# A change to a kernel

A Trainium2 kernel in raw Bass. Each change is traced through the code before it is run; then its result is given, and at the end why.

## The inputs

From the reference program:

~~~python
D_MODEL = 1024
BATCH = 1
SEQ = 512
DEPTH = 1
DEC_BATCH = 8
DEC_SEQ = 4
PAST_LEN = 4096
PAGE_SIZE = 128
RET_HEADS = 4
RET_QK_DIM = D_MODEL // 8
RET_V_DIM = D_MODEL // 4
RET_CHUNK = 128
RET_THETA = 10000.0
RET_QK = RET_HEADS * RET_QK_DIM
RET_V = RET_HEADS * RET_V_DIM
ATT_GROUPS = ((128, 1), (512, 4), (2048, 16))
N_GROUPS = 3
ATT_HEADS = 4
ATT_HEAD_DIM = 64
ROPE_DIM = ATT_HEAD_DIM // 4
ROPE_THETA = 500000.0
BAND_BLOCK = 128
ATT_W = N_GROUPS * ATT_HEADS * ATT_HEAD_DIM
ATT_OUT = ATT_HEADS * ATT_HEAD_DIM
D_FF = 2816
CONV_W = 3
EPS = 1e-6
IN_WIDTHS = (RET_QK, RET_QK, RET_V, RET_V, ATT_W, ATT_W, ATT_W, D_MODEL, D_MODEL)
D_IN = 2 * RET_QK + 2 * RET_V + 3 * ATT_W + 2 * D_MODEL
kernel_name = 'hybrid_retention_dilated_attn_convffn_step'
F32 = jnp.float32
_drawn_inputs = setup_inputs
def setup_inputs(seed: int = 0) -> dict:
    key = jax.random.key(seed)
    ks = jax.random.split(key, 24)
    nrm = jax.random.normal
    L = DEPTH
    def gain(k):
        return 1.0 + 0.02 * nrm(k, (L, D_MODEL), F32)
    def win_len(w):
        return min(w, PAST_LEN)
    return {
        'x_prompt': nrm(ks[0], (BATCH, SEQ, D_MODEL), F32),
        'x_sample': nrm(ks[1], (DEC_BATCH, DEC_SEQ, D_MODEL), F32),
        'cache_kv_g0': nrm(ks[2], (L, DEC_BATCH, win_len(ATT_GROUPS[0][0]), 2, ATT_HEADS, ATT_HEAD_DIM), F32),
        'cache_kv_g1': nrm(ks[3], (L, DEC_BATCH, win_len(ATT_GROUPS[1][0]), 2, ATT_HEADS, ATT_HEAD_DIM), F32),
        'cache_kv_g2': nrm(ks[4], (L, DEC_BATCH, win_len(ATT_GROUPS[2][0]), 2, ATT_HEADS, ATT_HEAD_DIM), F32),
        'state_ret': 0.5 * nrm(ks[5], (L, DEC_BATCH, RET_HEADS, RET_QK_DIM, RET_V_DIM), F32),
        'state_conv': nrm(ks[6], (L, DEC_BATCH, CONV_W - 1, 2 * D_FF), F32),
        'norm_mix_pre': gain(ks[7]),
        'w_in': nrm(ks[8], (L, D_MODEL, D_IN), F32) * D_MODEL ** -0.5,
        'w_branch_ret': nrm(ks[9], (L, RET_V, D_MODEL), F32) * RET_V ** -0.5,
        'w_branch_attn': nrm(ks[10], (L, ATT_OUT, D_MODEL), F32) * ATT_OUT ** -0.5,
        'w_out': nrm(ks[11], (L, D_MODEL, D_MODEL), F32) * D_MODEL ** -0.5,
        'norm_mix_post': gain(ks[12]),
        'norm_ffn_pre': gain(ks[13]),
        'w_ffn_up': nrm(ks[14], (L, D_MODEL, 2 * D_FF), F32) * D_MODEL ** -0.5,
        'conv_w': nrm(ks[15], (L, CONV_W, 2 * D_FF), F32) * CONV_W ** -0.5,
        'conv_b': 0.02 * nrm(ks[16], (L, 2 * D_FF), F32),
        'w_ffn_down': nrm(ks[17], (L, D_FF, D_MODEL), F32) * D_FF ** -0.5,
        'norm_ffn_post': gain(ks[18]),
    }
def setup_inputs(seed=0):
    import zlib
    import numpy as np
    out = dict(_drawn_inputs(seed))
    spreads = {}
    factors = {'norm_mix_post': 3.51, 'norm_ffn_pre': 2.754, 'conv_b': 3.427, 'norm_ffn_post': 5.004}
    for name, (base, spread) in spreads.items():
        noise = np.random.default_rng([zlib.crc32(name.encode()), seed]).standard_normal(out[name].shape)
        drawn = base * np.exp(spread * noise) if base else spread * noise
        out[name] = __import__('jax').numpy.asarray(drawn.astype(out[name].dtype))
    for name, factor in factors.items():
        out[name] = (out[name] * factor).astype(out[name].dtype)
    return out
~~~

## The kernel

This version passes the check below. Parts that the changes do not touch are left out, as marked.

~~~python
import itertools
import math
from contextlib import ExitStack
import numpy as np
import concourse.bass as bass
from concourse import mybir
D = 1024
KT = D // 128
SEQ = 512
NB = 8
DT = 4
TS = NB * DT
NTOK = SEQ + TS
# ... lines 14 to 17 left out
GROUPS = ((128, 1), (512, 4), (2048, 16))
NG, AH, HD = 3, 4, 64
# ... lines 20 to 24 left out
S_RET, S_ATT, S_RG, S_GB, S_GA, S_BA = 0, 16, 34, 42, 58, 66
# ... lines 26 to 30 left out
BLOCKS = ([(S_RET + 4 * n, 4, 2, 512) for n in range(4)] + [(S_ATT + 4 * n, 4, 2, 512) for n in range(4)]
# ... lines 32 to 37 left out
ROOTS = {key: n + 1 for n, key in enumerate((("m", 0), ("m", 1), ("h", 0), ("h", 1), ("m", 2), ("h", 2), ("m", 3), ("h", 3), ("m", 4), ("h", 4)))}
HEAD_COLS = {0: slice(0, 128), 1: slice(128, 256), 4: slice(256, 288), 2: slice(288, 416), 3: slice(416, 544)}
UP_HALVES = ((0, 288), (288, 256))
def rows(i):
    return 128 if i < 4 else TS
def cols(i):
    return slice(128 * i, 128 * i + rows(i))
def band_blocks(qb):
    return range(max(qb - 1, 0), qb + 1)
def score_width(qb):
# ... lines 48 to 54 stand in the diff
assert sum(PIECES_RG) + sum(PIECES_GB) == 48
def psum_uses():
    order = []
    for i in range(TILES):
        for half in range(2):
            order.append((("x", i, half), 5 + (2 * i + half) % 3))
    turned = lambda b: [(("t", b, i), 5 + i % 3) for i in range(TILES)]
    order += turned(BLK_RQ) + turned(BLK_RK)
    for c in range(4):
# ... lines 64 to 79 left out
    order += [(("st",), 4), (("sn",), 5), (("o", 7), 4), (("sp",), 6), (("spn",), 4), (("sv",), 7), (("so",), 5)]
    order += [(("ba", n, half), 5 + (2 * n + half) % 3) for n in range(KT) for half in range(2)]
    order.append((("os",), 5))
    for p, i in enumerate(NORM_ORDER):
# ... lines 84 to 87 left out
    for key, bank in order:
        out[key] = (bank, seen.get(bank, 0))
        seen[bank] = seen.get(bank, 0) + 1
# ... lines 91 to 93 left out
SPLIT_NO = {k: n for n, k in enumerate(SPLIT_KEYS)}
CA_FIELDS = (("ident", 128), ("acos", TILES * 16), ("asin", TILES * 16), ("amask", MASK_AT[4]), ("ms0", 128), ("mnew", NG * 32), ("hsel", 4))
CR_FIELDS = (("rcos", TILES * 64), ("rsin", TILES * 128), ("decT", RH * 128), ("qdec", RH * 128), ("kdec", RH),
             ("decTs", RH * 32), ("qdecs", RH * 32), ("kdecs", RH), ("kown", NB))
# ... lines 98 to 105 left out
def constant_tables():
# ... lines 107 to 114 left out
    pos[4, :TS] = PAST + np.arange(TS) % DT
# ... lines 116 to 127 left out
    for qb in range(4):
# ... lines 129 to 131 left out
        at_ = 4 * q + r
        masks += [np.where(j >= at_ if kb < qb else j <= at_, 0.0, NEG) for kb in band_blocks(qb)]
# ... lines 134 to 155 left out
    put(cr, CR_AT, "kown", (np.arange(3 * TS) % TS // 4)[:, None] == np.arange(NB)[None])
# ... lines 157 to 160 left out
GAMMA_STEP = [float(x) for x in np.exp(log_decay() * DT)]
def build_layer(nc, a, o):
    F, R = mybir.dt.float32, mybir.dt.float32r
# ... lines 164 to 166 left out
    def sb(name, at, shape, dt=F):
        return nc.alloc_sbuf_tensor_at(name, shape, dt, offset=base + 4 * at)
    T1h = sb("T1h", 0, [128, KT, NTOK], R)
    T1l = sb("T1l", 4352, [128, KT, NTOK], R)
    T1s = sb("T1s", 8704, [128, KT, TS])
    assert 8704 + KT * TS <= 8960
# ... lines 173 to 179 left out
    STAT = CONVP + 8 * FT
# ... lines 181 to 189 left out
    assert CR_N <= 2304
    X = (STAT + 144 + 7) // 8 * 8
    ATT = X + 17168
    SCR = ATT + 10368
    END = (229368 - base) // 4
    assert SCR + 7936 <= END, (SCR, END)
    cr_t = sb("cr", X, [128, CR_N])
    QT = X + 2304
# ... lines 198 to 200 left out
    V0 = QT + 6912
    vt = sb("v", V0, [128, 4, D])
    vs = sb("v_s", V0 + 4096, [128, D])
    RBq = sb("rope_q", V0 + 5120, [128, TILES, 512])
    assert V0 + 7680 <= ATT
    aqT = sb("aqT", ATT, [128, 6, NTOK])
    akT = sb("akT", ATT + 3264, [128, 6, NTOK])
    av = sb("av", ATT + 6528, [128, 4, 768])
    avs = sb("av_s", ATT + 9600, [128, 768])
    xin = sb("xin", ATT, [128, TILES, D])
    gpre = sb("gpre", ATT + 5120, [128, D])
    xn = sb("xn", ATT + 6144, [128, 2, D])
    junk = sb("junk", ATT + 8192, [128, D])
    rjunk = sb("rjunk", 8960, [128, DV])
    at = SCR
# ... lines 216 to 225 left out
    qm = sb("qm", at, [128, 2, NB, 32]); at += 512
    km = sb("km", at, [128, NB, 128], R); at += 1024
    PTs = sb("PTs", at, [128, RH, 32]); at += 128
    assert at <= END, (at, END)
    rTh = sb("rTh", X, [128, KT, NTOK], R)
    rTl = sb("rTl", X + 4352, [128, KT, NTOK], R)
    assert X + 8704 <= V0
    oT = (sb("oT0", SCR + 5760, [128, 4, NTOK]), sb("oT1", SCR, [128, 4, NTOK]))
    assert SCR + 5760 + 4 * NTOK <= END
    gt = sb("gt", V0 + 5120, [128, 4, NTOK])
    assert V0 + 5120 + 4 * NTOK <= V0 + 7680
    mixr = sb("mixr", V0, [128, KT, NTOK])
    gexp = sb("gexp", V0 + 5120, [128, NTOK])
    at = SCR
    sc = sb("sc", at, [128, 2, 512]); at += 1024
    pT = sb("pT", at, [128, 2, 512]); at += 1024
    qbc = [sb(f"qbc{n}", SCR + 2176 + 512 * n, [128, 2, 256]) for n in range(3)]
    assert 4 * NTOK <= 2176 and 2176 + 1536 <= 3840
    at = SCR + 3840
    kvk = sb("kvk", at, [128, 3, 2, 256]); at += 1536
    sTk = sb("sTk", at, [128, NG, 128]); at += 384
    aoh = sb("aoh", at, [128, 2, NTOK], R); at += 2 * NTOK
    aol = sb("aol", at, [128, 2, NTOK], R); at += 2 * NTOK
# ... lines 249 to 256 stand in the diff
    pad1 = sb("pad1", at, [128, 2, 1024]); at += 2048
    pnew = sb("pnew", at, [128, NG, 128]); at += 384
    qbd = [sb(f"qbd{g}", place, [128, 2, 128]) for g, place in enumerate((8704, 8960, V0 + 7424))]
    assert V0 + 5120 + 4 * NTOK <= V0 + 7424
    osel = sb("osel", at, [128, 4, HD]); at += 256
    orow = sb("orow", at, [128, HD]); at += 64
    aosf = sb("aosf", at, [128, 2, 32]); at += 64
    assert at <= SCR + 3840
    MT = ATT
    mTh = sb("mTh", MT, [128, KT, NTOK], R)
    mTl = sb("mTl", MT + 4352, [128, KT, NTOK], R)
    mTs = sb("mTs", MT + 8704, [128, KT, TS])
    mtmp = sb("mtmp", SCR, [128, 3, NTOK])
    xo = sb("xo", X, [128, TILES, D])
    xr = sb("xr", X + 5120, [128, TILES, D])
    gpost = sb("gpost", X + 10240, [128, D])
    gffn = sb("gffn", X + 11264, [128, D])
    tmpn = sb("tmpn", SCR + 1200, [128, 2, D])
    hn = sb("hn", SCR + 3248, [128, 2, D])
    njunk = sb("njunk", SCR + 5296, [128, D])
    out_split = [sb(f"out_split{n}", 2 * SLOT * n, [128, 2, SLOT], R) for n in range(4)]
    apart_hi = {S_OUT + 4: sb("apart_hi0", ATT + 9216, [128, SLOT], R), S_OUT + 6: sb("apart_hi1", X + 12288, [128, SLOT], R),
                S_OUT + 7: sb("apart_hi2", X + 13312, [128, SLOT], R)}
    apart_lo = {S_OUT + 4: sb("apart_lo0", SCR + 6912, [128, SLOT], R), S_OUT + 6: sb("apart_lo1", X + 14336, [128, SLOT], R),
                S_OUT + 7: sb("apart_lo2", X + 15360, [128, SLOT], R)}
    assert SCR + 6912 + SLOT <= END and ATT + 9216 + SLOT <= SCR
    fTh = sb("fTh", X + 5120, [128, FT * NTOK], R)
    fTl = sb("fTl", X + 17088, [128, FT * NTOK], R)
    fTs = sb("fTs", X + 29056, [128, FT * TS])
    U0 = X + 30464
    UW = 2 + SEQ + NB * 6
# ... lines 288 to 292 left out
    assert U0 + 3376 + 68 * FT <= END
# ... lines 294 to 297 left out
    assert U0 + 2048 <= U0 + 6 * UW
# ... lines 299 to 308 left out
    def sem(name):
        return ctx.enter_context(nc.semaphore(name))
    w_raw = [sem(f"w_raw{n}") for n in range(2)]
    w_hi, w_lo, w_used, w_seen = sem("w_hi"), sem("w_lo"), sem("w_used"), sem("w_seen")
    b_full = sem("b_full")
    b_free = [sem(f"b_free{i}") for i in range(TILES)]
    a_free = [sem(f"a_free{n}") for n in range(2)]
# ... lines 316 to 323 left out
    act_step, dve_step, pool_step = sem("act_step"), sem("dve_step"), sem("pool_step")
# ... lines 325 to 330 left out
    s1_out = [sem(f"s1_out{n}") for n in range(4)]
    on_sq, rt_ready, os_first = sem("on_sq"), sem("rt_ready"), sem("os_first")
    o_ready = sem("o_ready")
    e_ready, r_ready, r_hi, r_lo = sem("e_ready"), sem("r_ready"), sem("r_hi"), sem("r_lo")
    k_out, av_out = sem("k_out"), sem("av_out")
    qs_out = sem("qs_out")
    state_out_done = sem("state_out_done")
    windows_moved = sem("windows_moved")
# ... lines 339 to 345 stand in the diff
    s_max, s_exp, o_row, os_hi, os_lo = (sem(n) for n in ("s_max", "s_exp", "o_row", "os_hi", "os_lo"))
    branch_done = sem("branch_done")
    mix_sum, mix_hi, mix_lo = sem("mix_sum"), sem("mix_hi"), sem("mix_lo")
    n_sq, n_rt, x2_ready, h_ready = sem("n_sq"), sem("n_rt"), sem("x2_ready"), sem("h_ready")
    u_evac = [sem(f"u_evac{n}") for n in range(2)]
    conv_done, tail_done, head_ready, conv_tap = sem("conv_done"), sem("tail_done"), sem("head_ready"), sem("conv_tap")
    gelu_done, f_done, f_hi, f_lo = sem("gelu_done"), sem("f_done"), sem("f_hi"), sem("f_lo")
    half_sq, half_bias, x_scaled = sem("half_sq"), sem("half_bias"), sem("x_scaled")
# ... lines 354 to 373 left out
    w_dram, kv_dram = a["weights"], [a[f"cache_kv_g{g}"] for g in range(NG)]
# ... lines 375 to 379 left out
    def _(sp):
# ... lines 381 to 401 left out
        def move(g, b, piece, pieces):
            n = (GROUPS[g][0] - DT) * 512 // pieces
            inner = {0: 1, 1: 1, 2: 7}[g]
            flat = lambda t: t[0, bass.ds(b, 1)].rearrange("a w c h d -> (a w c h d)")
            cut = lambda t, at_: flat(t)[at_ + n * piece:at_ + n * piece + n].rearrange("(e r c) -> e r c", e=16, r=inner)
            sp.dma_start(cut(o[f"s_kv_g{g}"], 0), cut(kv_dram[g], DT * 512)).then_inc(windows_moved, 16)
        def load_beside_moves(first, b0):
            with sp.Fori(0, NB // 2) as it:
                for e in range(5):
                    load(it * 10 + (first + 2 * e))
# ... lines 412 to 421 left out
        load_beside_moves(S_UP + 2, NB // 2)
        with sp.Fori(0, (NSLOT - S_UP - 42) // 2) as it:
            load(it * 2 + (S_UP + 42))
        sp.wait_ge(k_out, 16 * (NG + 2))
        sp.wait_ge(av_out, 16 * (NG + 1))
        for g in range(NG):
            W = GROUPS[g][0]
            for which in range(2):
                sp.dma_start(o[f"s_kv_g{g}"][0, :, W - DT:W, which].rearrange("b t h d -> b t (h d)"),
                             new_kv_dram[:, which, 256 * g:256 * g + 256].rearrange("(b t) n -> b t n", b=NB)
                             ).then_inc(windows_moved, 16)
        sp.wait_ge(windows_moved, 16 * (NB * (8 + 2 + 1) + 2 * NG))
        for p, i in enumerate(LAST_ORDER):
# ... lines 435 to 441 left out
    def _(pool):
# ... lines 443 to 464 left out
        def store_prompt(which, g, prompt, signal):
            order = "(p n) h d -> p n (h d)" if which and g else "(n p) h d -> p n (h d)"
            dst = o[f"p_kv_g{g}"][0, 0, :, which].rearrange(order, p=128)
            pool.dma_start(dst, prompt[:, 4 - min(GROUPS[g][0], SEQ) // 128:4]).then_inc(signal, 16)
        pool.wait_ge(w_used, 2)
# ... lines 470 to 474 left out
        for c in range(4):
# ... lines 476 to 493 left out
            nc.gpsimd.tensor_tensor(km[0:3 * TS], ks3[0:3 * TS].bitcast(F).unsqueeze(1).broadcast_to([3 * TS, NB, 128]),
                                    crv("kown")[0:3 * TS].unsqueeze(2).broadcast_to([3 * TS, NB, 128]), ALU.mult
                                    ).then_inc(km_ready, 1)
            if c >= 1:
# ... lines 498 to 500 left out
                elif c == 2:
# ... lines 502 to 518 left out
        for g in range(NG):
            store_prompt(1, g, av[:, 0:4, 256 * g:256 * g + 256], av_out)
        pool.dma_start(new_kv_dram[:, 1, :], avs[0:TS, :]).then_inc(av_out, 16)
# ... lines 522 to 524 left out
        def load_piece(n):
            b, g, t = n // 6, n // 2 % NG, 2 * (n % 2)
            if n >= 3:
                pool.wait_ge(s_step, n - 2)
            if g == 0:
                pool.dma_start(kvk[:, n % 3, 0, :], kv_dram[0][0, b, :, 0].rearrange("n h d -> n (h d)")
                               ).then_inc(kk_in[n % 3], 16)
            else:
                src = kv_dram[g][0, b].rearrange("(n r) c h d -> n r c (h d)", r=GROUPS[g][1])[:, t:t + 2, 0]
# ... lines 534 to 537 left out
        pool.wait_ge(k_out, 16 * (NG + 2))
        for n in range(3):
            load_piece(n)
        for g in range(NG):
            last = nc.gpsimd.memset(qbd[g][:], 0.0)
        step(last)
        for g in range(NG):
            for hp in range(2):
                for par in range(2):
                    dst = qbd[g][64 * par:64 * par + 64, hp, :].rearrange("p (n h) -> p n h", h=4)[:, :, 2 * hp + par]
                    last = nc.gpsimd.tensor_copy(dst, aqT[64 * par:64 * par + 64, 2 * g + hp, SEQ:NTOK])
# ... lines 549 to 576 stand in the diff
            r = rows(i)
            pool.dma_start(xr[0:r, i, :], a["x_prompt"][0, 128 * i:128 * i + 128, :] if i < 4 else
                           a["x_sample"].rearrange("b t d -> (b t) d")).then_inc(x_again[i], 16)
        pool.wait_ge(w_raw[1], 16 * ((S_OUT + 5) // 2 + 1))
        load_residual(4)
        pool.dma_start(gpost[:], a["norm_mix_post"].broadcast_to([128, D])).then_inc(g2_in, 16)
        pool.wait_ge(w_raw[0], 16 * ((S_OUT + 6) // 2 + 1))
        load_residual(0)
        pool.dma_start(gffn[:], a["norm_ffn_pre"].broadcast_to([128, D])).then_inc(g2_in, 16)
        for i in (1, 2, 3):
            load_residual(i)
        pool.wait_ge(w_used, S_UP)
# ... lines 589 to 613 left out
        pool.wait_ge(k_out, 16 * (NG + 2))
        pool.wait_ge(av_out, 16 * (NG + 1))
# ... lines 616 to 618 left out
    def _(act):
# ... lines 620 to 624 left out
        def w_split(s):
            act.wait_ge(w_raw[s % 2], 16 * (s // 2 + 1))
            if S_OUT <= s <= S_OUT + 4:
                act.wait_ge(w_used, S_BA)
            elif s in (S_OUT + 5, S_UP):
                act.wait_ge(w_used, S_BA + (1 if s == S_UP else 2))
            elif s in (S_OUT + 6, S_OUT + 7):
                act.wait_ge(mix_sum, KT)
            elif s >= 2:
                act.wait_ge(w_used, s - 1)
# ... lines 635 to 644 left out
        def tile_end(bi, i):
            if i == 3:
                act.wait_ge(w_used, sum(BLOCKS[bi][:2]))
            else:
                act.wait_ge(b_full, 4 * bi + (2, 3, 4, 0, 1)[i])
        def sample_rows(b, width, dst, scales):
            quarter = width // 4
            ends, at_ = [], 0
            for w, scale in scales:
                at_ += w
                ends.append((at_, scale))
# ... lines 656 to 660 left out
        def evac_block(bi, dst, sample_dst, scales):
            tile_end(bi, 4)
            sample_rows(P[4], BLOCKS[bi][3], sample_dst, scales).then_inc(b_free[4], 1)
            for i in range(4):
                tile_end(bi, i)
                at_ = 0
                for w, scale in scales:
                    ins = nc.scalar.activation(dst(i)[:, at_:at_ + w], P[i][:, at_:at_ + w], ACT.Copy, scale=scale)
                    at_ += w
                ins.then_inc(b_free[i], 1)
        def turn_evac(bi):
            for i in range(TILES):
# ... lines 673 to 677 left out
                elif bi == BLK_RK:
                    parts = ((kT, 0, 0, 4),)
                elif bi == BLK_AQ:
                    parts = ((aqT, 0, 0, 4),)
                elif bi == BLK_AQK:
# ... lines 683 to 702 left out
        def roots(bi, x, junk_, at_, squared, rooted):
            act.wait_ge(half_bias, 2)
            for p, i in enumerate(LAST_ORDER):
# ... lines 706 to 712 left out
                nc.scalar.activation(junk_[0:r, 0:512], src, ACT.Square, accum_out=ss_n[0:r, at_ + i:at_ + i + 1]
                                     ).then_inc(squared, 1)
                act.wait_ge(squared, p + 1)
                nc.scalar.activation(rt_n[0:r, at_ + i:at_ + i + 1], ss_n[0:r, at_ + i:at_ + i + 1], ACT.Sqrt, scale=1.0 / D,
# ... lines 717 to 719 left out
        for i in range(TILES + 1):
# ... lines 721 to 729 left out
            if i:
                for half in range(2):
                    split_evac(("x", i - 1, half), T1h, T1s, 4 * half, i - 1)
            if i == 2:
                w_split(1)
        dests = {
# ... lines 736 to 739 left out
            BLK_AQ: (lambda i: RBq[:, i, :], ((512, HD ** -0.5),)),
            BLK_AQK: (lambda i: RBq[:, i, :], ((256, HD ** -0.5), (256, 1.0))),
# ... lines 742 to 780 left out
        for bi in range(BLK_OUT):
            first, n = BLOCKS[bi][:2]
            for s in range(n - 1):
                w_split(first + s + 2)
# ... lines 785 to 809 left out
            w_split(first + n + 1)
# ... lines 811 to 823 left out
        act.wait_ge(k_out, 16 * (NG + 2))
        for s in range(8):
# ... lines 826 to 830 left out
            act.wait_ge(w_used, S_RG + s + 1)
# ... lines 832 to 862 left out
        for s in range(16):
# ... lines 864 to 868 left out
            elif n:
                attended_hi(n - 1)
            w_split(S_GB + s + 2)
            if s % 2 == 0:
                act.wait_ge(w_used, S_GB + s + 1)
                if n:
                    act.wait_ge(a_free[1], 4 + n)
                nc.scalar.activation(gexp[:, 0:HALF], P[0][:, 0:HALF], ACT.Tanh, scale=0.5)
                nc.scalar.activation(gexp[:, HALF:NTOK], P[1][:, 0:HALF], ACT.Tanh, scale=0.5).then_inc(a_free[0], 1)
        def sample_exp():
            act.wait_ge(s_max, 1)
            nc.scalar.activation(srow[:], srow[:], ACT.Exp, bias=nm[:, 0:1], accum_out=den[:, 0:1]).then_inc(s_exp, 1)
        def sample_turned():
# ... lines 882 to 884 left out
            nc.scalar.activation(pad0[:].rearrange("p (q r) -> p q r", q=4)[:, :, 0:16], q4[:, :, 0:16], ACT.Copy)
            nc.scalar.activation(pad0[:].rearrange("p (q r) -> p q r", q=4)[:, :, 48:64], q4[:, :, 16:32], ACT.Copy)
            for g in range(2):
                src = b[:, 128 * (g + 1):128 * (g + 2)].rearrange("p (q j h) -> p q j h", q=4, j=8)
                dst = pad1[:, g, :].rearrange("p (q r) -> p q r", q=4)
# ... lines 890 to 894 left out
        def sample_attended():
            b = filled(act, ("so",))
            src = b[0:HD, 0:128].rearrange("p (n h) -> p n h", h=4)
            for h in range(AH):
                last = nc.scalar.activation(aosf[64 * (h % 2):64 * (h % 2) + 64, h // 2, :], src[:, :, h], ACT.Copy)
            last.then_inc(bank_free[USES[("so",)][0]], 1)
            emptied(act, ("so",))
            nc.scalar.activation(aoh[:, :, SEQ:NTOK], aosf[:], ACT.Copy).then_inc(os_hi, 1)
        for n in range(KT):
            if n == 0:
# ... lines 905 to 917 stand in the diff
            nc.scalar.activation(mTs[:, n, :], mtmp[:, n % 3, SEQ:NTOK], ACT.Copy, scale=0.5).then_inc(mix_hi, 1)
        for n in range(KT):
            if n in (1, 3, 5, 7):
                w_split(S_OUT + n // 2)
            if n:
                mix_high(n - 1)
        mix_high(KT - 1)
        def out_evac(i):
# ... lines 926 to 978 left out
        def hidden_hi(p):
            for half in range(2):
                split_evac(("h2", NORM_ORDER[p], half), T1h, None, 4 * half, NORM_ORDER[p])
# ... lines 982 to 997 left out
        def columns(at, n, j):
            q, t1 = n % 2, 2 * n + j + 1
            act.wait_ge(w_used, at * 2 + (S_UP + t1))
# ... lines 1001 to 1012 left out
        def product_hi(at, n):
# ... lines 1014 to 1016 left out
            place = (lambda x, w: bass.ds(x, w)) if not isinstance(at, int) else (lambda x, w: slice(x, x + w))
            nc.scalar.activation(fTh[:, place(at_f, SEQ)], cb[:, 0, 0:SEQ], ACT.Copy)
            nc.scalar.activation(fTh[:, place(at_f + SEQ, TS)].rearrange("p (b t) -> p b t", t=4), samp, ACT.Copy)
            nc.scalar.activation(fTs[:, place(at_s, TS)].rearrange("p (b t) -> p b t", t=4), samp, ACT.Copy
# ... lines 1021 to 1037 left out
        first, n = BLOCKS[BLK_DN][:2]
        for s in range(2 * n):
# ... lines 1040 to 1046 left out
            if first + s + 2 < NSLOT:
                w_split(first + s + 2)
        roots(BLK_DN + 1, fo, fjunk, 10, y_sq, y_rt)
    @block.tensor
    def _(pe):
        mm = nc.tensor.matmul
# ... lines 1053 to 1057 left out
        def turn(key, srcs, n, m=128):
            b, full = open_bank(key)
            for k, src in enumerate(srcs):
                last = nc.tensor.transpose(b[0:m, k * n:(k + 1) * n], src, ident[0:n, 0:n])
            last.then_inc(full, 1)
        def b_block(bi, Th, Tl, Ts, between=None, ready=None, operand=None, tail=1, ahead=0):
            first, n, per, w = BLOCKS[bi]
            quarter = w // 4
            def part(i, k, slot, kk):
# ... lines 1067 to 1074 left out
                one = mm(P[i][:, 0:w], xh, Wh, start=st, stop=False)
                mm(P[i][:, 0:w], xh, Wl, start=False, stop=False)
                return one, mm(P[i][:, 0:w], xl, Wh, start=False, stop=sp_)
            def sample_part(s):
                slot = first + s
# ... lines 1080 to 1088 left out
                for kk in range(per):
                    k = s * per + kk
                    for j in range(4):
                        at_ = kk * w + quarter * j
                        made.append(mm(P[4][32 * j:32 * j + TS, 0:quarter], Ts(k), wraw[:, slot % 2, at_:at_ + quarter],
# ... lines 1094 to 1096 left out
            for s in range(n):
                slot = first + s
# ... lines 1099 to 1130 left out
                if late:
                    made = [one for both in pair for one in sample_part(both)]
                    made[0].then_inc(w_used, 1)
                    made[-1].then_inc(w_seen, len(pair))
                else:
                    if pair:
                        ones[0].then_inc(w_seen, len(pair) + (ahead if s + 2 >= n else 0))
                    last.then_inc(w_used, tail if s == n - 1 else 1)
# ... lines 1139 to 1141 left out
        def a_tile(slot, Th, Tl, kt, banks, mid=None, w0=0):
            for half in range(2):
                if half and mid:
                    mid()
                dst = P[banks + half][:, 0:HALF]
                c = slice(HALF * half, HALF * half + HALF)
                for k in range(kt):
                    cut = slice(w0 + 128 * k, w0 + 128 * k + 128)
                    Wh, Wl = whi[:, slot % 2, cut], wlo[:, slot % 2, cut]
                    mm(dst, Wh, Th[:, k, c], start=k == 0, stop=False)
                    mm(dst, Wh, Tl[:, k, c], start=False, stop=False)
                    last = mm(dst, Wl, Th[:, k, c], start=False, stop=k == kt - 1)
            return last
        pe.wait_ge(ident_in, 16)
        def turn_wide(key, src, i, par):
            for half in range(2):
                turn((key, i, half), [src[0:rows(i), par, 128 * k:128 * k + 128] for k in range(4 * half, 4 * half + 4)],
# ... lines 1159 to 1162 left out
        T1 = (lambda k, c: T1h[:, k, c], lambda k, c: T1l[:, k, c], lambda k: T1s[:, k, :])
        T1_by_class = (lambda k, c: T1h[:, k, c.start // 128:SEQ:4], lambda k, c: T1l[:, k, c.start // 128:SEQ:4], T1[2])
        def turn_block(bi):
            src = RBk if bi == BLK_RK else RBq
            for i in range(TILES):
                pe.wait_ge(rope_done, 5 * ROPE_BLOCKS.index(bi) + i + 1)
                turn(("t", bi, i), [src[0:rows(i), i, 128 * k:128 * k + 128] for k in range(4)], rows(i))
        def scores(c):
# ... lines 1171 to 1174 left out
            for h in range(RH):
                last = mm(b[:, 128 * h:128 * h + 128], kT[:, h, cols(c)], qT[:, h, cols(c)], start=True, stop=True)
            last.then_inc(full, 1)
            if c == 0:
                b, full = open_bank(("Ss",))
                for h in range(RH):
                    last = mm(b[0:TS, 32 * h:32 * h + 32], kT[:, h, SEQ:NTOK], qT[:, h, SEQ:NTOK], start=True, stop=True)
                last.then_inc(full, 1)
        def outputs(c):
# ... lines 1184 to 1187 left out
            for j in range(2):
                b, full = open_bank(("O", c, j))
                for e in range(2):
                    h = 2 * j + e
                    dst = b[:, DV * e:DV * e + DV]
                    last = mm(dst, PT[:, h, :], vt[:, c, DV * h:DV * h + DV], start=True, stop=c == 0)
                    if c:
                        last = mm(dst, qd[:, h, :], state[:, h, :], start=False, stop=True)
                last.then_inc(full, 1)
        def updates(c, j):
            pe.wait_ge(kd_ready, c + 1)
            b, full = open_bank(("U", c, j))
            for e in range(2):
                h = 2 * j + e
                last = mm(b[:, DV * e:DV * e + DV], kd[:, 128 * h:128 * h + 128], vt[:, c, DV * h:DV * h + DV],
                          start=True, stop=True)
            last.then_inc(full, 1)
        def retention_part(c, s):
# ... lines 1206 to 1209 left out
            elif s == 1:
# ... lines 1211 to 1214 left out
            elif s == 2:
# ... lines 1216 to 1218 left out
        def sample_head(h):
            emptied(pe, ("Ss",))
            ob, ofull = open_bank(("Os", h))
            mm(ob[0:TS, 0:DV], PTs[0:TS, h, :], vs[0:TS, DV * h:DV * h + DV], start=True, stop=False)
            pe.wait_ge(qm_ready, h + 1)
            for e in range(2):
                for p in range(4):
                    if e == 0:
                        pe.wait_ge(s0_in[p], 16 * (h + 1))
                    last = mm(ob[32 * p:32 * p + TS, 0:DV], qm[:, h % 2, 2 * p + e, :], S0[:, p, e, :],
# ... lines 1229 to 1233 left out
        def sample_states(h, pairs):
            for p in pairs:
                b, full = open_bank(("Us", h, p))
                for e in range(2):
                    last = mm(b[:, DV * e:DV * e + DV], km[0:3 * TS, 2 * p + e, :], vs3[0:3 * TS, :], start=True, stop=True)
# ... lines 1239 to 1246 left out
        for bi in range(BLK_OUT):
            def between(s, bi=bi):
# ... lines 1249 to 1252 left out
                elif bi == BLK_AV2 and s == 0:
# ... lines 1254 to 1256 left out
        def turn_outputs(g, i):
# ... lines 1258 to 1260 left out
            turn(("r", g, i), [src[:, 128 * (4 * g + k):128 * (4 * g + k) + 128] for k in range(4)], r)
        for s in range(8):
# ... lines 1263 to 1266 left out
            else:
                pe.wait_ge(a_free[s % 2], s // 2)
            a_tile(S_RG + s, T1h, T1l, KT, 2 * (s % 2), (lambda s=s: turn_outputs(s // 2, 4)) if s in (1, 3) else None
                   ).then_inc(w_used, 1)
# ... lines 1271 to 1274 left out
        def att_scores(n):
# ... lines 1276 to 1278 left out
            for g in (1, 2):
                for r in range(4):
                    for e in range(2):
                        half = slice(64 * e, 64 * e + 64)
                        mm(banks[e][0][32 * r:32 * r + 32, deep * (g - 1):deep * g],
                           aqT[half, 2 * g + hp, 128 * qb + 32 * r:128 * qb + 32 * r + 32], akT[half, 2 * g + hp, r:128 * (qb + 1):4],
                           start=True, stop=True)
            first = band_blocks(qb)[0]
            for e in range(2):
                half = slice(64 * e, 64 * e + 64)
                mm(banks[e][0][:, 2 * deep:score_width(qb)], aqT[half, hp, tile], akT[half, hp, 128 * first:tile.stop],
                   start=True, stop=True).then_inc(banks[e][1], 1)
        def att_turn(n):
            qb = n // 2
            deep = 32 * (qb + 1)
            for e in range(2):
# ... lines 1295 to 1298 left out
                for k in range(len(band_blocks(qb))):
                    at_ = 2 * deep + 128 * k
                    last = nc.tensor.transpose(b[:, 256 + 128 * k:384 + 128 * k], sc[:, e, at_:at_ + 128], ident)
                last.then_inc(full, 1)
        def att_values(n):
# ... lines 1304 to 1308 left out
            for k, kb in enumerate(band_blocks(qb)):
                for e in range(2):
                    h = 64 * (2 * hp + e)
                    mm(b[64 * e:64 * e + 64, 0:128], av[:, kb, h:h + 64], pT[:, e, 256 + 128 * k:384 + 128 * k],
                       start=k == 0, stop=False)
            for g in (1, 2):
                for r in range(4):
                    for e in range(2):
                        h = 256 * g + 64 * (2 * hp + e)
                        at_ = 128 * (g - 1) + 32 * r
                        last = mm(b[64 * e:64 * e + 64, 32 * r:32 * r + 32], av[0:deep, r, h:h + 64],
                                  pT[0:deep, e, at_:at_ + 32], start=False, stop=g == 2 and r == 3)
# ... lines 1321 to 1325 left out
        for s in range(16):
            slot, n = S_GB + s, s // 2
# ... lines 1328 to 1338 left out
            pe.wait_ge(a_free[s % 2], 4 + n)
            if s % 2 == 0:
                a_tile(slot, T1h, T1l, KT, 0, middle).then_inc(w_used, 1)
            else:
                a_tile(slot, rTh, rTl, KT, 2, middle).then_inc(w_used, 1)
        def sample_scores():
            pe.wait_ge(s_step, 48)
            turn(("st",), [sTk[:, g, :] for g in range(NG)], 128)
            pe.wait_ge(qbd_ready, 1)
            b, full = open_bank(("sn",))
            for g in range(NG):
                for hp in range(2):
                    last = mm(b[:, 32 * g:32 * g + 32], qbd[g][:, hp, :], akT[:, 2 * g + hp, SEQ:NTOK], start=hp == 0, stop=hp == 1)
            last.then_inc(full, 1)
        def sample_turn():
            pe.wait_ge(s_probs, 1)
            turn(("sp",), [srow[:, g, 0:128] for g in range(NG)], 128)
            turn(("spn",), [srow[:, g, 128:160] for g in range(NG)], 128, 32)
        def sample_values(e, g):
            if e == 0 and g == 0:
                emptied(pe, ("sp",))
# ... lines 1360 to 1387 stand in the diff
            elif n == 1:
# ... lines 1389 to 1405 stand in the diff
            for half in range(2):
                b, full = open_bank(("ba", n, half))
                dst = b[:, 0:HALF]
                c = slice(HALF * half, HALF * half + HALF)
                for k in range(2):
                    cut = slice(w0 + 128 * k, w0 + 128 * k + 128)
                    Wh, Wl = whi[:, slot % 2, cut], wlo[:, slot % 2, cut]
                    mm(dst, Wh, aoh[:, k, c], start=k == 0, stop=False)
                    mm(dst, Wh, aol[:, k, c], start=False, stop=False)
                    last = mm(dst, Wl, aoh[:, k, c], start=False, stop=k == 1)
                last.then_inc(full, 1)
        def branch_slot_done(n):
            emptied(pe, ("ba", n, 1))
            pe.sem_inc(w_used, 1)
        def out_sample(bi, s, b):
            first, n, per, w = BLOCKS[bi]
            slot, quarter = first + s, w // 4
            pe.wait_ge(w_raw[slot % 2], 16 * (slot // 2 + 1))
            for kk in range(per):
                k = s * per + kk
                for j in range(4):
                    at_ = kk * w + quarter * j
                    last = mm(b[32 * j:32 * j + TS, 0:quarter], mTs[:, k, :], wraw[:, slot % 2, at_:at_ + quarter],
                              start=k == 0, stop=k == n * per - 1)
            return last
        def out_tile(bi, i, s, seen=0, full=False):
            first, n, per, w = BLOCKS[bi]
            hi, lo = w_halves(first + s)
            for kk in range(per):
                k = s * per + kk
                Wh, Wl = hi[:, kk * w:(kk + 1) * w], lo[:, kk * w:(kk + 1) * w]
                one = mm(P[i][:, 0:w], mTh[:, k, cols(i)], Wh, start=k == 0, stop=False)
# ... lines 1438 to 1441 left out
                mm(P[i][:, 0:w], mTh[:, k, cols(i)], Wl, start=False, stop=False)
                last = mm(P[i][:, 0:w], mTl[:, k, cols(i)], Wh, start=False, stop=k == n * per - 1)
# ... lines 1444 to 1450 left out
        def out_step(s):
# ... lines 1452 to 1457 left out
            for i in range(4):
# ... lines 1459 to 1461 left out
                if s == 3:
                    if i < 3:
                        last.then_inc(b_full, 1)
                    else:
                        last.then_inc(w_used, 4)
# ... lines 1467 to 1469 left out
        pe.wait_ge(a_free[0], 16)
        pe.wait_ge(a_free[1], 16)
# ... lines 1472 to 1486 left out
        def out_rows(p, turned):
# ... lines 1488 to 1497 left out
            if i == 3:
                last.then_inc(w_used, 4)
# ... lines 1500 to 1505 left out
        def up_half(j, half):
            at_, width = UP_HALVES[half]
            dst = P[2 * j + half][:, 0:width]
            c = slice(at_, at_ + width)
            for k in range(KT):
                cut = slice(128 * k, 128 * k + 128)
                Wh, Wl = whi[:, j, cut], wlo[:, j, cut]
                mm(dst, Wh, T1h[:, k, c], start=k == 0, stop=False)
                mm(dst, Wh, T1l[:, k, c], start=False, stop=False)
                last = mm(dst, Wl, T1h[:, k, c], start=False, stop=k == KT - 1)
# ... lines 1516 to 1536 left out
        up_half(0, 1).then_inc(w_used, 1)
        up_half(1, 1).then_inc(w_used, 1)
        def up_pair(at, n):
            for j in range(2):
# ... lines 1541 to 1543 left out
                up_half(j, 1).then_inc(w_used, 1)
# ... lines 1545 to 1565 left out
    def _(dve):
# ... lines 1567 to 1621 left out
        for i in range(TILES + 1):
# ... lines 1623 to 1628 left out
            if i:
                for half in range(2):
                    split_evac(("x", i - 1, half), T1h, T1l, 4 * half, i - 1)
# ... lines 1632 to 1660 left out
        def sample_queries(h):
            if h >= 2:
                filled(dve, ("Os", h - 2))
            dst = bass.AP(qm, (h % 2) * 256, [[512, 128], [36, NB], [1, DT]])
            v.tensor_tensor(dst, qT[:, h, SEQ:NTOK].rearrange("p (b t) -> p b t", t=DT),
                            crv("qdecs", RH)[:, h, :].rearrange("p (b t) -> p b t", t=DT), ALU.mult).then_inc(qm_ready, 1)
# ... lines 1667 to 1693 left out
        for bi in range(BLK_OUT):
            first, n = BLOCKS[bi][:2]
            for s in range(n - 1):
                w_split(first + s + 2)
# ... lines 1698 to 1712 left out
            w_split(first + n + 1)
# ... lines 1714 to 1721 left out
        def sample_piece():
            n = next(pieces)
            b, g, t = n // 6, n // 2 % NG, 2 * (n % 2)
            dve.wait_ge(kk_in[n % 3], 16 * (n // 3 + 1))
            dve.wait_ge(q_in[n % 3], 16 * (n // 3 + 1))
            if n:
                dve.wait_ge(s_step, n)
            keys = kvk[:, n % 3, 0, :].unsqueeze(1).broadcast_to([128, 2, 256]) if g == 0 else kvk[:, n % 3]
            step(v.tensor_tensor(prod[:].rearrange("p (t n) -> p t n", t=2), keys, qbc[n % 3][:], ALU.mult))
            v.tensor_reduce(sTk[:, g, 16 * b + 4 * t:16 * b + 4 * t + 8], prod[:].rearrange("p (k d) -> p k d", d=HD), AX.X,
                            ALU.add).then_inc(s_step, 1)
        def gated_output(k):
# ... lines 1734 to 1736 left out
            dve.wait_ge(a_free[k % 2], k // 2 + 1)
# ... lines 1738 to 1741 left out
        for s in range(8):
# ... lines 1743 to 1748 left out
            ins.then_inc(a_free[s % 2], 1)
# ... lines 1750 to 1789 left out
        for s in range(16):
# ... lines 1791 to 1794 left out
            elif n:
                attended_lo(n - 1)
            sample_piece()
            w_split(S_GB + s + 2)
            if s % 2:
                dve.wait_ge(w_used, S_GB + s + 1)
                dve.wait_ge(a_free[0], 4 + n + 1)
                gated(n, gexp[:], 2, mixr[:, n, :], a_free[1])
            for _ in range(PIECES_GB[s] - 1):
                sample_piece()
        def sample_softmax():
            b = filled(dve, ("st",))
            v.tensor_tensor(srow[:, 0, 0:128], b[:, 0:128], cav("ms0"), ALU.add)
            v.tensor_copy(srow[:, 1:3, 0:128], b[:, 128:384].rearrange("p (g n) -> p g n", g=2)).then_inc(bank_free[4], 1)
            b = filled(dve, ("sn",))
            v.tensor_tensor(srow[:, :, 128:160], b[:, 0:96].rearrange("p (g n) -> p g n", g=NG), cav("mnew", NG), ALU.add
                            ).then_inc(bank_free[5], 1)
            emptied(dve, ("sn",))
            step(v.tensor_reduce(rden[:, 0:1], srow[:], AX.XY, ALU.max))
            v.tensor_scalar(nm[:, 0:1], rden[:, 0:1], -1.0, None, ALU.mult).then_inc(s_max, 1)
            dve.wait_ge(s_exp, 1)
            step(v.reciprocal(rden[:, 1:2], den[:, 0:1]))
            v.tensor_scalar(srow[:], srow[:], rden[:, 1:2], None, ALU.mult).then_inc(s_probs, 1)
        def sample_own_head():
            b = filled(dve, ("sv",))
            v.tensor_tensor(osel[:], b[:, 0:256].rearrange("p (h d) -> p h d", h=AH),
                            cav("hsel").unsqueeze(2).broadcast_to([128, AH, HD]), ALU.mult).then_inc(bank_free[7], 1)
            emptied(dve, ("sv",))
            v.tensor_reduce(orow[:], osel[:].rearrange("p h d -> p d h"), AX.X, ALU.add).then_inc(o_row, 1)
        def sample_attended_lo():
            dve.wait_ge(os_hi, 1)
            v.tensor_tensor(aol[:, :, SEQ:NTOK], aosf[:], aoh[:, :, SEQ:NTOK].bitcast(F), ALU.subtract).then_inc(os_lo, 1)
# ... lines 1827 to 1835 stand in the diff
            v.scalar_tensor_tensor(mTl[:, n, :], mtmp[:, p, :], 0.5, mTh[:, n, :].bitcast(F), ALU.mult, ALU.subtract
                                   ).then_inc(mix_lo, 1)
        def branch_gated(n):
            if n >= 3:
                dve.wait_ge(mix_lo, n - 2)
            for half in range(2):
                key = ("ba", n, half)
                b = filled(dve, key)
                c = slice(HALF * half, HALF * half + HALF)
# ... lines 1845 to 1849 left out
        for n in range(KT):
# ... lines 1851 to 1857 left out
        mix_low(KT - 1)
# ... lines 1859 to 1862 left out
        def scaled(out, x, i, at_, gain, signal):
            r = rows(i)
            rs = rs_n[0:r, at_ + i:at_ + i + 1]
            step(v.reciprocal(rs, rt_n[0:r, at_ + i:at_ + i + 1]))
# ... lines 1867 to 1893 left out
        def hidden_lo(p):
            for half in range(2):
                split_evac(("h2", NORM_ORDER[p], half), T1h, T1l, 4 * half, NORM_ORDER[p])
# ... lines 1897 to 1952 left out
        first, n = BLOCKS[BLK_DN][:2]
        for s in range(2 * n):
            if s == 2 * n - 1:
                half_means(2 * TILES)
            if first + s + 2 < NSLOT:
                w_split(first + s + 2)
# ... lines 1959 to 1965 left out
        for p, i in enumerate(LAST_ORDER):
# ... lines 1967 to 1979 left out
_OUTS = (("y_prompt", (1, SEQ, D)), ("y_sample", (NB, DT, D)),
         ("p_kv_g0", (1, 1, 128, 2, AH, HD)), ("p_kv_g1", (1, 1, 512, 2, AH, HD)), ("p_kv_g2", (1, 1, 512, 2, AH, HD)),
         ("p_ret", (1, 1, RH, DK, DV)), ("p_conv", (1, 1, 2, 2 * DFF)),
         ("s_kv_g0", (1, NB, 128, 2, AH, HD)), ("s_kv_g1", (1, NB, 512, 2, AH, HD)), ("s_kv_g2", (1, NB, 2048, 2, AH, HD)),
         ("s_ret", (1, NB, RH, DK, DV)), ("s_conv", (1, NB, 2, 2 * DFF)))
# ... lines 1985 to 2006 left out
def kernel(**inputs):
# ... lines 2008 to 2016 left out
    arrays["conv_state"] = np.ascontiguousarray(
        inp["state_conv"][0].reshape(NB * 2, 2 * FT, 128).transpose(2, 1, 0).reshape(128, -1))
# ... lines 2019 to 2026 left out
~~~

## The check

Each version is built for the chip and then run in the instruction-level simulator with its race detector on. The run must end, and the outputs must be finite and agree with the reference within bounds. A version can fail by a data race, a semaphore race, a deadlock, NaN or inf, wrong values, a read of memory that it has not written, or a refusal by the build. The simulator fills memory that was never written with NaN and refuses most reads of bytes that still belong to an earlier tile. The race detector takes semaphore waits and drains, with what follows from them, as order. Queue order serves between TensorE's matmuls and transposes, except in the row-tile case below; on another engine it does not order a compute instruction's write after an earlier compute instruction's read, whatever the distance. It also counts as data races, when nothing orders them, two engines on one PSUM bank and 32-partition quadrant, reads included; two matmuls from different row tiles of one tiling mode into one bank and quadrant; and two Pool instructions in which different Q7 cores both read or both write the same 16 partitions, the cores being counted from each operand's start partition. A wait on an engine's compute instruction covers its earlier compute instructions. Most reads of SBUF or PSUM bytes last written under another tensor's name are refused, padding included.

## Change 1, to the kernel above

~~~diff
--- before.py
+++ after.py
@@ -48,7 +48,7 @@
     return 64 * (qb + 1) + 128 * len(band_blocks(qb))
 MASK_AT = tuple(sum(score_width(q) for q in range(qb)) for qb in range(5))
 def value_piece(n):
-    e, g, q = n // 12, n % 12 // 4, n % 4
+    e, g, q = n // 8, 1 + n % 8 // 4, n % 4
     return 2 * q + e, g
 PIECES_RG = 8 * (1,)
 PIECES_GB = 8 * (3, 2)
@@ -249,8 +249,9 @@
     assert at <= SCR + 7936
     prod = sb("prod", X + 8704, [128, 512])
     sga = sb("sga", X, [128, KT, NTOK])
-    kvv = (sb("kvv0", X + 4352, [128, 3, DT, 256]), sb("kvv1", V0 + 4352, [128, 3, DT, 256]),
-           sb("kvv2", ATT + 6528, [128, 3, DT, 256]))
+    kvv = [sb(f"kvv{n}", place, [128, 3, DT, 256]) for n, place in enumerate((ATT, X + 4352, V0 + 4352, ATT + 6528))]
+    kvw = [sb(f"kvw{b}", SCR + 3840 + 256 * b if b < 6 else X + 8288 + 256 * (b - 6), [128, 256]) for b in range(NB)]
+    assert SCR + 3840 + 6 * 256 <= SCR + 5376 and X + 7808 + NG * 160 <= X + 8288 and X + 8800 <= V0
     srow = sb("srow", X + 7808, [128, NG, 160])
     at = SCR
     pad0 = sb("pad0", at, [128, 256]); at += 256
@@ -339,7 +340,8 @@
     maxed, exped, probs = sem("maxed"), sem("exped"), sem("probs")
     o_hi = sem("o_hi")
     kk_in = [sem(f"kk_in{n}") for n in range(3)]
-    kv_in = [sem(f"kv_in{n}") for n in range(9)]
+    kv_in = [sem(f"kv_in{n}") for n in range(12)]
+    kw_in = [sem(f"kw_in{e}") for e in range(2)]
     q_in = [sem(f"q_in{n}") for n in range(3)]
     s_step, pads_ready, qbd_ready, v_used, s_probs = (sem("s_step"), sem("pads_ready"), sem("qbd_ready"),
                                                      sem("v_used"), sem("s_probs"))
@@ -549,28 +551,36 @@
         last.then_inc(qbd_ready, 1)
         for n in range(3, 48):
             load_piece(n)
-        pool.wait_ge(av_out, 16 * (NG + 1))
-        pool.wait_ge(w_used, S_GA)
         def load_values(n):
             b, g = value_piece(n)
-            if n >= 9:
-                pool.wait_ge(v_used, n - 8)
-            elif n == 3:
-                pool.wait_ge(a_free[1], 12)
-            place = kvv[n % 9 // 3][:, n % 3]
-            if g == 0:
-                pool.dma_start(place[:, 0, :], kv_dram[0][0, b, :, 1].rearrange("n h d -> n (h d)")
-                               ).then_inc(kv_in[n % 9], 16)
-            else:
-                src = kv_dram[g][0, b].rearrange("(n r) c h d -> n r c (h d)", r=GROUPS[g][1])[:, 0:DT, 1]
-                pool.dma_start(place, src).then_inc(kv_in[n % 9], 16)
-        for n in range(6):
+            if n >= 12:
+                pool.wait_ge(v_used, n - 11)
+            src = kv_dram[g][0, b].rearrange("(n r) c h d -> n r c (h d)", r=GROUPS[g][1])[:, 0:DT, 1]
+            pool.dma_start(kvv[n % 12 // 3][:, n % 3], src).then_inc(kv_in[n % 12], 16)
+        def load_near_values(e):
+            for q in range(4):
+                b = 2 * q + e
+                pool.dma_start(kvw[b][:], kv_dram[0][0, b, :, 1].rearrange("n h d -> n (h d)")).then_inc(kw_in[e], 16)
+        pool.wait_ge(qbd_ready, 1)
+        pool.wait_ge(w_used, S_GB + 15)
+        for n in range(3):
             load_values(n)
-        pool.wait_ge(qbd_ready, 1)
+        pool.wait_ge(s_step, 48)
+        load_near_values(0)
+        pool.wait_ge(w_used, S_GB + 16)
+        for n in range(3, 6):
+            load_values(n)
+        pool.wait_ge(a_free[1], 12)
+        for n in range(6, 9):
+            load_values(n)
+        pool.wait_ge(av_out, 16 * (NG + 1))
         filled(pool, ("o", 7))
         nc.gpsimd.memset(pad0[:], 0.0).then_inc(pads_ready, 1)
         nc.gpsimd.memset(pad1[:], 0.0).then_inc(pads_ready, 1)
-        for n in range(6, 24):
+        for n in range(9, 12):
+            load_values(n)
+        load_near_values(1)
+        for n in range(12, 16):
             load_values(n)
         pool.wait_ge(mix_lo, KT)
         def load_residual(i):
@@ -905,13 +915,13 @@
                 turned_probs(7)
             elif n == 1:
                 attended_hi(7)
+            if n in (0, 1, 6):
+                {0: sample_exp, 1: sample_turned, 6: sample_attended}[n]()
             w_split(S_GA + n + 2)
             act.wait_ge(w_used, S_GA + n + 1)
             p = n % 2
             nc.scalar.activation(sga[:, n, 0:HALF], P[2 * p][:, 0:HALF], ACT.Tanh, scale=0.5)
             nc.scalar.activation(sga[:, n, HALF:NTOK], P[2 * p + 1][:, 0:HALF], ACT.Tanh, scale=0.5).then_inc(a_free[p], 1)
-            if n in (0, 1, 6):
-                {0: sample_exp, 1: sample_turned, 6: sample_attended}[n]()
         def mix_high(n):
             act.wait_ge(mix_sum, n + 1)
             nc.scalar.activation(mTh[:, n, :], mtmp[:, n % 3, :], ACT.Copy, scale=0.5)
@@ -1360,28 +1370,40 @@
                 emptied(pe, ("spn",))
                 open_bank(("sv",))
             b, full = P[7], bank_full[7]
-            first = 12 * e + 4 * g
+            first = 8 * e + 4 * (g - 1)
             rows_of = lambda q: b[32 * q:32 * q + 32, 0:256]
-            place = lambda n: kvv[n % 9 // 3][:, n % 3]
-            for q in range(4):
-                n = first + q
-                pe.wait_ge(kv_in[n % 9], 16 * (n // 9 + 1))
-            for t in range(DT if g else 1):
+            if g == 0:
+                pe.wait_ge(kw_in[e], 64)
                 for q in range(4):
-                    bb, n = 2 * q + e, first + q
-                    if g:
+                    bb = 2 * q + e
+                    last = mm(rows_of(q), pad0[:, 32 * bb:32 * bb + 32], kvw[bb][:], start=e == 0, stop=False)
+            else:
+                for q in range(4):
+                    n = first + q
+                    pe.wait_ge(kv_in[n % 12], 16 * (n // 12 + 1))
+                for t in range(DT):
+                    for q in range(4):
+                        bb, n = 2 * q + e, first + q
                         at_ = 32 * (4 * bb + t)
-                        last = mm(rows_of(q), pad1[:, g - 1, at_:at_ + 32], place(n)[:, t, :], start=False, stop=False)
-                    else:
-                        last = mm(rows_of(q), pad0[:, 32 * bb:32 * bb + 32], place(n)[:, 0, :], start=e == 0, stop=False)
-                    if t == (DT - 1 if g else 0):
-                        last.then_inc(v_used, 1)
+                        last = mm(rows_of(q), pad1[:, g - 1, at_:at_ + 32], kvv[n % 12 // 3][:, n % 3, t, :], start=False, stop=False)
+                        if t == DT - 1:
+                            last.then_inc(v_used, 1)
             if e == 1 and g == NG - 1:
                 for gg in range(NG):
                     for q in range(4):
                         last = mm(rows_of(q), pnew[0:TS, gg, 32 * q:32 * q + 32], avs[0:TS, 256 * gg:256 * gg + 256],
                                   start=False, stop=gg == 2)
                 last.then_inc(full, 1)
+        def ga_middle(n):
+            if n == 0:
+                sample_scores()
+            elif n == 1:
+                sample_turn()
+            elif n in (2, 3):
+                sample_values(0, 2 * (n - 2))
+            elif n == 6:
+                pe.wait_ge(o_row, 1)
+                turn(("so",), [orow[:, :]], 128, HD)
         for n in range(KT):
             if n == 0:
                 att_turn(7)
@@ -1389,17 +1411,9 @@
                 att_values(7)
             pe.wait_ge(w_lo, S_GA + n + 1)
             pe.wait_ge(a_free[n % 2], 12 + n // 2)
-            a_tile(S_GA + n, T1h, T1l, KT, 2 * (n % 2)).then_inc(w_used, 1)
-            if n == 0:
-                sample_scores()
-            elif n == 1:
-                sample_turn()
-            elif n < 6:
-                for e, g in (((0, 0), (0, 1)), ((0, 2), (1, 0)), ((1, 1),), ((1, 2),))[n - 2]:
-                    sample_values(e, g)
-            elif n == 6:
-                pe.wait_ge(o_row, 1)
-                turn(("so",), [orow[:, :]], 128, HD)
+            a_tile(S_GA + n, T1h, T1l, KT, 2 * (n % 2), (lambda n=n: ga_middle(n))).then_inc(w_used, 1)
+            for e, g in {2: ((0, 1),), 3: ((1, 0),), 4: ((1, 1),), 5: ((1, 2),)}.get(n, ()):
+                sample_values(e, g)
         def branch(n):
             slot, w0 = S_BA + n // 4, BA_W * (n % 4)
             pe.wait_ge(w_lo, slot + 1)
@@ -1827,9 +1841,12 @@
         for n in range(KT):
             if n == 1:
                 attended_lo(7)
+            if n == 0:
+                sample_softmax()
+            elif n == 6:
+                sample_own_head()
+                sample_attended_lo()
             w_split(S_GA + n + 2)
-            if n in (0, 5, 6):
-                {0: sample_softmax, 5: sample_own_head, 6: sample_attended_lo}[n]()
         def mix_low(n):
             p = n % 3
             dve.wait_ge(mix_hi, n + 1)
~~~

### Trace

1. The hunks in order.
- `value_piece`: 16 pieces, groups 1 and 2 only.
- `kvv` becomes four tensors at ATT, X+4352, V0+4352 and ATT+6528; eight `kvw` tensors are new.
- `kv_in` grows from 9 to 12 semaphores; `kw_in` adds 2.
- Pool queue: loads are re-ordered under different waits.
- ACT: `sample_exp`, `sample_turned`, `sample_attended` move ahead of `w_split`.
- PE: `sample_values` reads `kvw` for g == 0 and `kvv[n % 12 // 3]` otherwise; `ga_middle` runs between the halves of `a_tile`.
- DVE: `sample_softmax` moves ahead of its split; own head and attended-lo both sit at n == 6.

2. Indices. n=0 gives e=0, g=1, q=0; n=7 gives e=0, g=2, q=3; n=8 gives e=1, g=1; n=15 gives e=1, g=2, q=3. PE uses `first = 8 * e + 4 * (g - 1)`: 0, 4, 8, 12. These agree. PE value order is (0,0) in tile 2, (0,1) after it, (0,2) in the middle of tile 3, (1,0) after it, then (1,1), (1,2). `v_used` therefore rises in the order n=0..15. Load 12 waits for 1, load 15 for 4, each the last read of n-12. `kv_in` waits 16 for n<12 and 32 for 12..15. No slot is reused early.

3. Spaces, in words. Each `kvv` is 3072. `kvv0` covers ATT..+3072, inside `aqT` (3264); `akT` starts at +3264 and survives for `sample_scores`. `kvv1` covers X+4352..7424, under `srow` at 7808. `kvv2` covers V0+4352..7424, ending where `qbd[2]` starts and beginning where `mixr` ends (8·544 = 4352). `kvv3` covers exactly `av`; `avs` at +9600 is kept. `kvw0..5` cover SCR+3840..5376, exactly `kvk`; `sTk` begins at 5376. `kvw6` and `kvw7` cover X+8288..8800, after `srow`'s end (7808+480 = 8288), over the tail of `rTl` (to X+8704) and the head of `prod`.

4. Does `kvw6` overwrite `rTl` while tile S_GB+15 still reads it? `load_near_values(0)` contains b=6 and is issued before the explicit `pool.wait_ge(w_used, S_GB + 16)`. It does wait `s_step` 48. `PIECES_RG` supplies 8 pieces and `PIECES_GB` 40. At s=15 DVE does one piece, then `dve.wait_ge(w_used, S_GB + s + 1)` = S_GB+16, the gating, then `range(PIECES_GB[s] - 1)` = one more piece, the 48th. So `s_step` 48 follows the completed last matmul on `rTl`. The same wait covers `kvk` and `prod`, whose last readers are that piece. The hazard is closed by that DVE wait.

5. Does `kvv0` overwrite live `aqT`? The Pool copies into `qbd` are covered by `qbd_ready`. The PE readers end with `att_scores(7)`; the load waits `w_used` S_GB+15, the end of tile S_GB+14. The lines that place `att_scores(7)` are left out. Visible structure: ACT and DVE attend n-1 on odd slots, and `att_turn(7)` comes before tile S_GA, so scores of 7 at slot 14 fit. A placement in slot 15 is not shown; this remains a residual risk.

6. Other loads. n=3..5 (`kvv1` over `rTl`) wait S_GB+16. n=6..8 (`kvv2` over `gexp`) wait `a_free[1]` 12 = 4 + 8 gatings, the last DVE read of `gexp`. n=9..11 (`kvv3` over `av`) follow `av_out` and `filled(pool, ("o", 7))`, the last `att_values`. The removed early `av_out` wait is restored before the only loads that need it.

7. Shared `kw_in[e]`: four DMAs add 16 each and PE waits 64. The Trainium skill's DMA page warns that an intermediate value says nothing about which bytes landed; only the full total is used here, so it is sound. e=0 and e=1 have separate semaphores.

8. Deadlock, tile 0. PE enters with w_lo S_GA+1 (split at s=14), `a_free[0]` 12, runs half 0, then waits `s_step` 48, which depends on nothing in tile 0. `st`, `sn` fill; DVE softmax raises `s_max`; ACT, after `turned_probs(7)`, runs `sample_exp`; DVE finishes `s_probs`. ACT then splits S_GA+2, needing `w_used` S_GA+1, and PE's second half needs neither.

9. Tile 1. w_lo S_GA+2 came from s=15. PE runs `att_values(7)`; bank 4 is released by softmax. ACT `attended_hi(7)` needs `att_values(7)` and the n=0 work before it, and DVE `attended_lo(7)` needs `attended_hi(7)` besides. The middle opens `sp` and `spn`. ACT `sample_turned` needs these and `pads_ready`; Pool reaches the memsets after loads 0..8, which need no `v_used`. The wait on `o` 7 is met before the middle. Split S_GA+3 follows tile 1. No cycle.

10. Tiles 2 to 5. Tile 2 needs w_lo S_GA+3 (split S_GA+2, n=0) and `a_free[0]` 13 (tanh n=0). Its middle needs `sp`, `spn` emptied and `kw_in[0]`. Loads 9..11 and near values 1 precede Pool's first `v_used` wait, so (1,1) on n=8..11 is fed; 12..15 need only n=0..3.

11. Tile 6. It needs w_lo S_GA+7 (split at n=4) and `a_free[0]` 15 (tanh n=4). DVE `sample_own_head` waits `sv`, filled after tile 5, and gives `o_row`; PE turns `so`; ACT `sample_attended` gives `os_hi`; DVE `sample_attended_lo` proceeds. Tile 7 needs w_lo S_GA+8, split at n=5. The chain is linear.

12. PSUM. `a_tile` uses banks 0..3; the inserted work uses 4..7, and the order st, sn, o7, sp, spn, sv, so matches `psum_uses`. `start=e == 0` in (0,0) remains the first write of each quadrant of bank 7; per the skill's PSUM page it clears bank × quadrant, so four q in four quadrants do not disturb each other. Later matmuls use start=False.

13. Later overlays. `mTh` covers `kvv0`, `mTl` covers `kvv3`. `mix_high` waits `mix_sum`, which follows filled `ba` banks, issued on PE after all `sample_values`. `xr` covers `kvw6`, `kvw7` and part of `kvv1`; its loads wait `mix_lo` KT. Moved ACT writes to pads and `pnew` follow `pads_ready` and `s_probs`, after the last `qbc` read.

14. Semaphores. Five are added. The full total cannot be formed, since declarations are left out.

15. Weighing. No certain fault appears. The riskiest new access is `kvw6` over `rTl`, closed by DVE's wait for `w_used` S_GB+16 before piece 48. Unseen remain the place of `att_scores(7)` and the semaphore total. The forecast is a pass.

Verdict before the run: it passes the check (chance of passing: 81 in 100).

### Result

The version passed the check.

## Why change 1 passed

A near version failed with a data race:

~~~text
RaceCondition: Single-core race (core 0)
WRITE(kvv0_105) without proper synchronization with prior op READ(aqT_65) which is Pool instruction #89, but this WRITE is only synchronized with Pool instructions through #88. The current op is SDMA packets on SWDGE queue 0 (qPoolDynamic) engines 0,1,2,3,4,5,6,7,8,9,10,11,12,13,14,15 (#140 on engine 0).
Prior Instruction I-809 :  PL TensorCopy wait:S[pool_step]>=13 out=[dt.float32@qbd0_121_set:[[256, 64], [4, 32]]] in=[dt.float32@aqT_65_set+512:[[3264, 64], [1, 32]]] 
[cut]
~~~

From that version to this one:

~~~diff
--- before.py
+++ after.py
@@ -562,4 +562,5 @@
                 b = 2 * q + e
                 pool.dma_start(kvw[b][:], kv_dram[0][0, b, :, 1].rearrange("n h d -> n (h d)")).then_inc(kw_in[e], 16)
+        pool.wait_ge(qbd_ready, 1)
         pool.wait_ge(w_used, S_GB + 15)
         for n in range(3):
@@ -573,5 +574,4 @@
         for n in range(6, 9):
             load_values(n)
-        pool.wait_ge(qbd_ready, 1)
         pool.wait_ge(av_out, 16 * (NG + 1))
         filled(pool, ("o", 7))
~~~

The weakest place is the new first buffer. `kvv` now starts with a tensor at `ATT`, over bytes of `aqT`. Pool copies those query columns into `qbd` earlier in its own queue than the first three value loads into that buffer; between them the printed code issues only the key loads of pieces 3 to 47.

`pool.wait_ge(qbd_ready, 1)` stands before those loads, and `last.then_inc(qbd_ready, 1)` sits on the last of the twelve copies. A wait on an engine's compute instruction covers its earlier compute instructions, so all twelve reads are finished.

The near version has that wait only after the loads of pieces 6 to 8. Its message names the pair: a write of `kvv0` against the read of `aqT` by `I-809`, a `TensorCopy` into `qbd0`, with order reaching only Pool instruction #88 while the read is #89. The wait that stayed in front, `w_used` at `S_GB + 15`, comes from TensorE, which waits for `qbd_ready` only later, in `sample_scores`. It therefore carries no order from the copies.

The rule comes from the check and the message: queue order on Pool does not order a write after an earlier compute instruction's read. The kernel before the change could wait after loads 0 to 5, because its buffers `kvv0` and `kvv1` lay at `X + 4352` and `V0 + 4352`, away from `aqT`.

On a chip. No chip run of this version is shown, and a pass in the simulator leaves that open.

The trace in hindsight. The forecast was right. Step 5 decided it: "The Pool copies into `qbd` are covered by `qbd_ready`" is exactly the order whose absence made the near version race. The last step ranked `kvw6` over `rTl` as riskiest; step 4 closes that by the 48th piece (8 + 40), issued after DVE's wait for `w_used` at S_GB + 16.

One statement is false: step 13 says that `mTl` covers `kvv3`. `mTl` spans ATT+4352 to ATT+8704 and `kvv3` spans ATT+6528 to ATT+9600, so the tail of `kvv3` lies under `mTs` (from ATT+8704) and `apart_hi0` (from ATT+9216). Those writes are also late enough: `mTs` is written in `mix_high`, and the split of S_OUT+4 waits for `w_used` at S_BA, the end of tile 7, which TensorE issues after all `sample_values`. Step 5 left the place of `att_scores(7)` as a guess over left-out lines, and steps 9 and 13 leaned on unseen bodies for the bank 4 release order and the pad writes. The passing run settles these for the simulator, and the successful build settles step 14's doubt about the semaphore total.

To carry over. When a DMA destination is moved onto a buffer that the issuing engine's own compute instructions have just read, check that a wait on the last such read stands before the first DMA, since a wait that fitted the old address may come too late.
